# A change to a kernel

A Trainium2 kernel in raw Bass. Each change is traced through the code before it is run; then its result is given, and at the end why.

## The inputs

From the reference program:

~~~python
D_MODEL = 1024
BATCH = 1
SEQ = 256
DEPTH = 1
HEAD_DIM = 64
SB_HEADS = 8
DIL_GROUPS = ((128, 1), (512, 4), (2048, 16))
DIL_HEADS_PER_GROUP = 4
N_DIL_GROUPS = len(DIL_GROUPS)
DIL_HEADS = DIL_HEADS_PER_GROUP * N_DIL_GROUPS
SB_WIDTH = SB_HEADS * HEAD_DIM
DIL_WIDTH = DIL_HEADS * HEAD_DIM
DIL_OUT_WIDTH = DIL_HEADS_PER_GROUP * HEAD_DIM
IN_COLS = 3 * SB_WIDTH + 3 * DIL_WIDTH + 2 * D_MODEL
Q_BLOCK = 128
ROPE_THETA = 10000.0
PEER_HEADS = 8
PEER_NKEYS = 128
PEER_EXPERTS = PEER_NKEYS * PEER_NKEYS
PEER_QDIM = 256
PEER_HALF = PEER_QDIM // 2
PEER_TOPK = 16
PEER_TOKEN_CHUNK = 128
N_MOD = 6
EPS = 1e-6
PLE_DIM = 256
SGU_CHUNK = 128
SGU_GROUPS = 8
SGU_WIDTH = D_MODEL
SGU_GROUP_DIM = SGU_WIDTH // SGU_GROUPS
ATT_HEADS = 16
ATT_WIDTH = ATT_HEADS * HEAD_DIM
MOBA_BLOCK = 256
MOBA_TOPK = 3
Q_CHUNK = 64
REL_BUCKETS = 32
REL_MAX_DIST = 1024
D_FF = 4 * D_MODEL
SPLITS = (SGU_WIDTH, SGU_WIDTH, ATT_WIDTH, ATT_WIDTH, ATT_WIDTH, D_MODEL, D_MODEL)
def setup_inputs(seed=0):
    out = dict(first_inputs(seed))
    for name, value in second_inputs(seed + 1).items():
        if name != "x":
            out[name + "_2"] = value
    return out
def setup_inputs(seed=0):
    import zlib
    import numpy as np
    out = dict(_drawn_inputs(seed))
    spreads = {}
    factors = {'b_ada': 5.446,
     'g_mix': 8.0,
     'g_ffn': 6.124,
     'ln_v_g_2': 4.943,
     'ln_v_b_2': 8.0,
     'norm_ple_g_2': 26.278}
    for name, (base, spread) in spreads.items():
        noise = np.random.default_rng([zlib.crc32(name.encode()), seed]).standard_normal(out[name].shape)
        drawn = base * np.exp(spread * noise) if base else spread * noise
        out[name] = __import__('jax').numpy.asarray(drawn.astype(out[name].dtype))
    for name, factor in factors.items():
        out[name] = (out[name] * factor).astype(out[name].dtype)
    return out
~~~

## The kernel

This version passes the check below. Parts that the changes do not touch are left out, as marked.

~~~python
from contextlib import ExitStack
import numpy as np
import concourse.bass as bass
from concourse import mybir
F32 = mybir.dt.float32
U32 = mybir.dt.uint32
ALU = mybir.AluOpType
ACT = mybir.ActivationFunctionType
AX = mybir.AxisListType
P = 128
T, D = 256, 1024
TT, KC = T // P, D // P
HD = 64
# ... lines 14 to 25 left out
SCALE = HD ** -0.5
GELU_A, GELU_C = 0.044715, float(np.sqrt(2.0 / np.pi))
# ... lines 28 to 34 left out
BY_TENSOR = (2, 0, 2) + 9 * (0,)
CHUNKS = (0, 2, 1, 3) + tuple(range(4, 12))
NTH = {ch: n for n, ch in enumerate(CHUNKS)}
ARENA = 28964
BANKS = ("M0", "M1", "SA", "S0", "S1", "T0", "T1", "OT")
VECTORS = ("c", "g_mix", "g_ffn", "g_final", "norm_mix_g_2", "norm_ffn_g_2", "norm_ple_g_2", "norm_final_g_2")
STICKS = [(s, j) for lo in (0, 2) for s in ("sq", "sk") for j in (lo, lo + 1)]
FIRST = list(STICKS)
FIRST += [("sv", j) for j in range(SB_PAIRS)]
FIRST += [(s, x) for x in range(6) for s in ("dq", "dk")]
# ... lines 45 to 54 left out
WINDOW = {name: w for w, (name, _) in enumerate(GROUPS)}
# ... lines 56 to 74 left out
    by = "DVE" if by_vector(n) else "PE"
# ... lines 76 to 101 left out
SLOT, BEFORE = {}, {}
loads, held = [0] * RING, [None] * RING
order = list(range(RING))
for n, name in enumerate(FIRST):
# ... lines 106 to 122 left out
LAST = ((("ple0", 0, 512), ("ple1", 512, 1024)), (("ple0", 0, 512), ("ple1", 512, 768), ("ple1b", 768, 1024)))
class Steps:
    def __init__(self, sem):
        self.sem, self.n, self.reg, self.per, self.at = sem, 0, None, 0, 0
    def tick(self):
        self.n += 1
        return self.sem
# ... lines 130 to 136 left out
def build(nc, A, K, out):
    with ExitStack() as ctx:
        def sb(name, shape, dt=F32):
            return ctx.enter_context(nc.sbuf_tensor(name, shape, dt))
        def sem(name):
            return ctx.enter_context(nc.semaphore(name))
# ... lines 143 to 146 left out
        xT = sb("xT", [P, KC, T])
        hT = sb("hT", [P, KC, T])
        tmp = sb("tmp", [P, KC, T])
        merged = sb("merged", [P, KC, T])
        roots = sb("roots", [P, 2, T])
# ... lines 152 to 156 left out
        col = {n: vecT[:, KC * i:KC * (i + 1)] for i, n in enumerate(VECTORS)}
# ... lines 158 to 164 left out
        iota = sb("iota", [P, TOPK])[:, :]
        arena = sb("arena", [P, ARENA])
        carved = [0]
        def carve(*shape, dt=F32):
            n = int(np.prod(shape))
            ap = arena[:, carved[0]:carved[0] + n]
            carved[0] += n
            assert carved[0] <= ARENA, carved[0]
            if dt is not F32:
                ap = ap.bitcast(dt)
            if len(shape) == 2:
                ap = ap.rearrange("p (a b) -> p a b", b=shape[1])
            elif len(shape) == 3:
                ap = ap.rearrange("p (a b c) -> p a b c", b=shape[1], c=shape[2])
            return ap
        at_gate = carved[0]
        gate = carve(TT * KC, 2, P)
        qs, ks = carve(SB_PAIRS, T), carve(SB_PAIRS, T)
        vs = carve(TT, SBW)
        at_dil = carved[0]
        roped = carve(DIL_G * DIL_HP, 2, T)
        vd = carve(TT, DILW)
        osb, odl = carve(SB_PAIRS, T), carve(DIL_HP, T)
        mark = carved[0]
        zm, ez, sp = carve(2, 512), carve(2, 512), carve(2, 512)
        carved[0] = mark
# ... lines 191 to 203 stand in the diff
        dg = carve(8, P)
        mark = carved[0]
        ada_sum = carve(3, 512)
        carved[0] = mark
        qT = carve(4, P)
        s16 = carve(2, TOPK)
        i16 = carve(2, TOPK, dt=U32)
        i16f = carve(2, TOPK)
        cand, cand_w = carve(TOPK, TOPK), carve(TOPK * TOPK)
        hot = carve(2 * TOPK, TOPK)
        pos = carve(TOPK, dt=U32)
        pos_ab = carve(2, TOPK, dt=U32)
        pos_f = carve(2, TOPK)
        pick = carve(2, TOPK)
# ... lines 218 to 228 left out
        tile_merged = merged[:, 0:4, :].rearrange("p a t -> p (a t)").rearrange("p (c t) -> p c t", t=P)
        h_rows = [h_rows0, merged[:, 4:8, :].rearrange("p a t -> p (a t)")]
        row_slots = [own_rows[:, n, :] for n in range(OWN)]
        row_slots += [b[:, :, :].rearrange("p c t -> p (c t)") for b in (tmp, merged)]
        row_slots += [ring[:, n:n + 2, :, :].rearrange("p s c n -> p (s c n)") for n in range(0, VR, 2)]
        ada_slots = [arena[:, lo:lo + KC * 512].rearrange("p (c n) -> p c n", n=512)
                     for lo in (at_rows, at_rows + KC * 512, at_gate, at_dil)]
# ... lines 236 to 255 left out
        rel1 = carve(AH, T)
# ... lines 257 to 261 left out
        z2 = merged[:, 0:2, :].rearrange("p a t -> p (a t)")
        sq2 = merged[:, 2:4, :].rearrange("p a t -> p (a t)")
# ... lines 264 to 267 left out
        ps = {b: None for b in BANKS}
# ... lines 269 to 273 left out
        ps["T0"], ps["T1"] = twin[:, 0:512], twin[:, 512:1024]
        ps["OT"] = ctx.enter_context(nc.psum_tensor("ps_OT", [P, 512], F32))[:, :]
        done = {b: sem(f"done_{b}") for b in BANKS}
        free = {b: sem(f"free_{b}") for b in BANKS}
        claims = {b: 0 for b in BANKS}
        use = {}
        quarter_done = {}
        tile_in = [sem(f"tile_in{s}") for s in range(RING)]
        vec_in, ident_in, x_in, key_in, const_in, const2_in = (
            sem(n) for n in ("vec_in", "ident_in", "x_in", "key_in", "const_in", "const2_in"))
        ada_in = [sem(f"ada_in{s}") for s in range(4)]
        ada_used, ada_ready, mod_ready = sem("ada_used"), sem("ada_ready"), sem("mod_ready")
        setup_done, silu_half, silu_ready = sem("setup_done"), sem("silu_half"), sem("silu_ready")
        sq_ready = sem("sq_ready")
# ... lines 288 to 294 stand in the diff
        rows_in = [sem(f"rows_in{s}") for s in range(ROW_SLOTS)]
        dotted, v_used, v_added = sem("dotted"), sem("v_used"), sem("v_added")
        act_arg, act_tanh, wgt_ready, diag_ready = sem("act_arg"), sem("act_tanh"), sem("wgt_ready"), sem("diag_ready")
        w_used = sem("w_used")
        tables_in, mask_in, sgu_ready = sem("tables_in"), sem("mask_in"), sem("sgu_ready")
        diag2_ready, vec_a_in, vec_b_in = sem("diag2_ready"), sem("vec_a_in"), sem("vec_b_in")
        x_sum, root_3, x_mid, root_4, r4_ready = (sem(n) for n in ("x_sum", "root_3", "x_mid", "root_4", "r4_ready"))
        gelu_sq, gelu_arg, gelu_th, gelu_done = (sem(n) for n in ("gelu_sq", "gelu_arg", "gelu_th", "gelu_done"))
        ln_mean, ln_root, v_normed = sem("ln_mean"), sem("ln_root"), sem("v_normed")
        soft_max, soft_exp, soft_inverse = sem("soft_max"), sem("soft_exp"), sem("soft_inverse")
        gate_th, gate_used, merged2 = sem("gate_th"), sem("gate_used"), sem("merged2")
        x_out2, x_ff2, root_6, r6_ready = sem("x_out2"), sem("x_ff2"), sem("root_6"), sem("r6_ready")
        ple_th, ple_used, x_ple, last_sq, r7_ready = (sem(n) for n in ("ple_th", "ple_used", "x_ple", "last_sq", "r7_ready"))
        sum_ready, root_7 = sem("sum_ready"), sem("root_7")
        o_gained, o_ready = sem("o_gained"), sem("o_ready")
        rel1_in = sem("rel1_in")
        out_done = sem("out_done")
        dve_step, act_step = sem("dve_step"), sem("act_step")
        def last_tanh(lo, hi):
            return z2 if hi <= 512 else sq2[:, lo - 512:hi - 512]
# ... lines 315 to 321 left out
        def produced(name):
            bank, n = use[name]
            return done[bank], n + 1
        def emptied(name):
            bank, n = use[name]
            return free[bank], n + 1
        def released(name):
            return free[use[name][0]]
# ... lines 330 to 341 left out
        def _(pe):
            mm = nc.tensor.matmul
            projections = [0]
            def claim(bank, name):
                n = claims[bank]
                claims[bank] += 1
                use[name] = (bank, n)
                if n > 0:
                    pe.wait_ge(free[bank], n)
                return ps[bank]
            def claim_m(name):
                projections[0] += 1
                return claim(f"M{(projections[0] + 1) % 2}", name)
            def finish(m, name):
                m.then_inc(done[use[name][0]], 1)
# ... lines 357 to 360 left out
            def both_tiles(name):
                bank = claim_m(name)
                w = tile(name)
                for c in range(KC):
                    m = mm(bank[:, 0:T], w[:, c, :], hT[:, c, :], start=c == 0, stop=c == KC - 1)
                finish(m, name)
            def stick_half(i, half):
                name, b, lo = STICKS[i], ("M0", "M1", "T0", "T1")[i // 2], i % 2 * T
# ... lines 369 to 372 left out
                for c in range(4 * half, 4 * half + 4):
                    if i == 0:
                        pe.wait_ge(h_norm1, c + 1)
                    m = mm(ps[b][:, lo:lo + T], w[:, c, :], hT[:, c, :], start=i % 2 == c == 0, stop=i % 2 == 1 and c == KC - 1)
                if half == i % 2 == 1:
                    finish(m, name)
            def values(name, tt, tiles):
# ... lines 380 to 382 left out
                lo, n = SLOT[tiles[0]][0], len(tiles)
                for c in range(KC):
                    m = mm(bank[:, 0:n * P], hT[:, c, tile_tok(tt)], ring[:, lo:lo + n, c, :],
                           start=c == 0, stop=c == KC - 1)
                finish(m, name)
            def ada_columns(ch):
                bank = claim("S0" if ch in (0, 1, 10) else "S1", ("ada", ch))
                if ch < 4:
                    pe.wait_ge(ada_in[ch], 16)
                    for b in range(BY_TENSOR[ch]):
                        for c in range(KC):
                            mm(bank[:, b:b + 1], ada_slots[ch][:, c, b * P:(b + 1) * P], silu_c[:, 1, c:c + 1],
                               start=c == 0, stop=c == KC - 1)
                pe.wait_ge(ada_ready, NTH[ch] + 1)
                for b in range(BY_TENSOR[ch], 4):
                    m = mm(bank[:, b:b + 1], ada_sum[:, NTH[ch] % 3, b * P:(b + 1) * P], ones[:, 0:1],
                           start=True, stop=True)
                finish(m, ("ada", ch))
            def head_rows(hh):
                return slice(HD * (hh % 2), HD * (hh % 2) + HD)
            def stick_scores0():
# ... lines 404 to 406 left out
                banks = claim("SA", ("score0", 0)), claim("S0", ("score0", 1))
                for j in range(SB_PAIRS):
                    for g in range(2):
                        r = head_rows(g)
                        m = mm(banks[g][:, j * P:(j + 1) * P], ks[r, j, 0:P], qs[r, j, 0:P], start=True, stop=True)
                        if j == SB_PAIRS - 1:
                            finish(m, ("score0", g))
            def stick_sums0(g):
                bank = claim(f"T{g}", ("sums0", g))
                pe.wait_ge(stick_sp, g + 1)
                finish(mm(bank, tri, sp[:, g, :], start=True, stop=True), ("sums0", g))
            def stick_out0():
                bank = claim("OT", "stick0")
                pe.wait_ge(*emptied(("sv", 0)))
                for g in range(2):
                    r = head_rows(g)
                    pe.wait_ge(stick_p, g + 1)
                    for j in range(SB_PAIRS):
                        h = 2 * j + g
                        m = mm(bank[r, j * P:(j + 1) * P], vs[:, 0, h * HD:(h + 1) * HD], ez[:, g, j * P:(j + 1) * P],
                               start=True, stop=True)
                finish(m, "stick0")
            def stick_scores1(g):
                r = head_rows(g)
                for b, keys, name in (("S0", 0, "score1k0"), ("S1", 1, "score1k1")):
                    bank = claim(b, (name, g))
                    for j in range(SB_PAIRS):
                        m = mm(bank[:, j * P:(j + 1) * P], ks[r, j, tile_tok(keys)], qs[r, j, P:T], start=True, stop=True)
                    finish(m, (name, g))
            def stick_sums1(g):
                old, new = claim("SA", ("sums1k0", g)), claim("S1", ("sums1k1", g))
                pe.wait_ge(stick_sp, 2 + g + 1)
                mm(old, tri, sp[:, 0, :], start=True, stop=False)
                finish(mm(old, ones[:, :], sp[:, 1, :], start=False, stop=True), ("sums1k0", g))
                finish(mm(new, tri, sp[:, 1, :], start=True, stop=True), ("sums1k1", g))
            def stick_out1(g):
                bank = claim("OT", ("stick1", g))
                r = head_rows(g)
                pe.wait_ge(*emptied(("lsv", 1)))
                pe.wait_ge(stick_p, 2 + g + 1)
                for j in range(SB_PAIRS):
                    h = 2 * j + g
                    for keys in range(2):
# ... lines 450 to 460 stand in the diff
                bank = claim(("SA", "S0")[h], ("dil0", i, h))
                pe.wait_ge(roped_ready, pair(i, DIL_G - 1) + 1)
                r = head_rows(h)
                for g in range(DIL_G):
                    x = pair(i, g)
                    m = mm(bank[:, g * P:(g + 1) * P], roped[r, x, 0, 0:P], roped[r, x, 1, 0:P], start=True, stop=True)
                finish(m, ("dil0", i, h))
            def dil_turn0(i, h):
                bank = claim(f"T{h}", ("turn0", i, h))
                pe.wait_ge(dil_p, 2 * i + h + 1)
                for g in range(DIL_G):
                    m = nc.tensor.transpose(bank[:, g * P:(g + 1) * P], sd[:, h, g * P:(g + 1) * P], ident[:, :])
                finish(m, ("turn0", i, h))
            def dil_out0(i):
                bank = claim("OT", ("dilo0", i))
                pe.wait_ge(*emptied(("dvB", 0)))
                for h in range(2):
                    r = head_rows(h)
                    pe.wait_ge(*emptied(("turn0", i, h)))
                    for g in range(DIL_G):
                        at = (2 * g + i) * P + h * HD
                        m = mm(bank[r, 0:P], vd[:, 0, at:at + HD], pt[:, h, g * P:(g + 1) * P],
                               start=g == 0, stop=g == DIL_G - 1)
                finish(m, ("dilo0", i))
            def dil_scores1(i, h):
                low, high = claim("S0", ("dil1a", i, h)), claim("S1", ("dil1b", i, h))
                r = head_rows(h)
                for g in range(DIL_G):
                    x = pair(i, g)
                    bank = low[:, g * T:(g + 1) * T] if g < 2 else high[:, 0:T]
                    m = mm(bank, roped[r, x, 0, P:T], roped[r, x, 1, :], start=True, stop=True)
                    if g > 0:
                        finish(m, (("dil1a", "dil1b")[g - 1], i, h))
            def dil_turn1(i, h):
                pe.wait_ge(dil_p, 4 + 2 * i + h + 1)
                for part, b in enumerate(("SA", "S0")):
                    bank = claim(b, ("turn1", i, h, part))
# ... lines 498 to 500 left out
                    finish(m, ("turn1", i, h, part))
            def dil_out1(i):
                bank = claim("OT", ("dilo1", i))
                pe.wait_ge(*emptied(("dvB", 1)))
                pe.wait_ge(*emptied(("ldvA", 1)))
                for h in range(2):
# ... lines 507 to 509 left out
                    for g in range(DIL_G):
                        at = (2 * g + i) * P + h * HD
                        for keys in range(2):
                            n = 2 * g + keys
                            m = mm(bank[r, 0:P], vd[:, keys, at:at + HD], pt[:, h, n * P:(n + 1) * P],
                                   start=n == 0, stop=n == 5)
                finish(m, ("dilo1", i))
            def tile_gate(t, name):
                bank = claim_m(name)
                w = tile(name)
                for c in range(KC):
                    m = mm(bank[:, 0:P], w[:, c, :], hT[:, c, tile_tok(t)], start=c == 0, stop=c == KC - 1)
                finish(m, name)
            def branches(t, c):
# ... lines 524 to 528 left out
                for n in range(4):
                    mm(bank[:, 0:P], w[:, n, :], osb[:, n, tile_tok(t)], start=n == 0, stop=n == 3)
                for n in range(2):
                    m = mm(bank[:, P:2 * P], w[:, 4 + n, :], odl[:, n, tile_tok(t)], start=n == 0, stop=n == 1)
                finish(m, (f"br{t}", c))
            def out1(t, k):
                bank = claim_m((f"out{t}", k))
                w = tile((f"out{t}", k))
                for c in range(KC):
                    if k == 0:
                        pe.wait_ge(merged_tile, KC * t + c + 1)
                    m = mm(bank[:, 0:P], w[:, c, :], tile_merged[:, c, :], start=c == 0, stop=c == KC - 1)
                finish(m, (f"out{t}", k))
            def tile_norm(bank, name, nth):
                b = claim(bank, name)
                for c in range(KC):
                    pe.wait_ge(sq_ready, KC * nth + c + 1)
                    m = mm(b[:, 0:P], ones[:, :], squares[:, c, :], start=c == 0, stop=c == KC - 1)
                finish(m, name)
            def norm_part(c):
                pe.wait_ge(sq_ready, KC + c + 1)
                m = mm(ps["SA"][:, 0:P], ones[:, :], squares[:, c, :], start=c == 0, stop=c == KC - 1)
                if c == KC - 1:
                    finish(m, ("norm2", 0))
            def turn_rows(t, half, b):
                bank = claim(b, ("rows", t, half))
# ... lines 555 to 558 left out
                finish(m, ("rows", t, half))
            def query(u, half):
                t, h = divmod(u, NH)
                name = (f"q{u}", half)
                bank = claim_m(name) if u < NH + 2 else claim("SA", name)
                w = tile(name)
                for c in range(KC):
                    if u in (0, NH) and half == 0:
                        pe.wait_ge(h_norm2, KC * t + c + 1)
                    m = mm(bank[:, 0:P], w[:, c, :], hT[:, c, tile_tok(t)], start=c == 0, stop=c == KC - 1)
                finish(m, (f"q{u}", half))
            def scores(u):
                bank = claim("OT", ("sub", u))
                for half in range(2):
                    pe.wait_ge(*emptied((f"q{u}", half)))
                    m = mm(bank[:, half * NK:(half + 1) * NK], qT[:, 2 * (u % 2) + half, :],
                           keysT[:, 2 * head_of(u) + half, :], start=True, stop=True)
                finish(m, ("sub", u))
            def half_scores(half):
                name = ("sub", 0, half)
                bank = claim(("OT", "T0")[half], name)
                pe.wait_ge(*emptied(("q0", half)))
                finish(mm(bank[:, 0:NK], qT[:, half, :], keysT[:, half, :], start=True, stop=True), name)
            def accumulate(n):
# ... lines 583 to 587 left out
                if first:
                    claim("T0", ("y", t, 0))
                    claim("T1", ("y", t, 1))
                pe.wait_ge(diag_ready, i + 1)
                pe.wait_ge(*landed_rows(n))
                low = mm(twin[:, 0:512], dg[:, i % 8, :], down_row(n)[:, 0:512], start=first, stop=last)
                high = mm(twin[:, 512:1024], dg[:, i % 8, :], down_row(n)[:, 512:1024], start=first, stop=last)
                if last:
                    finish(low, ("y", t, 0))
                    finish(high, ("y", t, 1))
# ... lines 598 to 601 left out
            def turn_x(t, half):
                bank = claim(("S0", "S1")[half], ("xrows", t, half))
# ... lines 604 to 607 left out
                finish(m, ("xrows", t, half))
            def spread_gt2(half):
                bank = claim(("S0", "S1")[half], ("gt2", half))
                pe.wait_ge(diag2_ready, 1)
                m = mm(bank, ones[:, :], gt2_diag[:, 4 * half:4 * half + 4, :], start=True, stop=True)
                finish(m, ("gt2", half))
# ... lines 614 to 616 left out
            bank = claim("SA", "norm1")
            for c in range(KC):
                pe.wait_ge(sq_ready, c + 1)
                m = mm(bank[:, 0:T], ones[:, :], tmp[:, c, :], start=c == 0, stop=c == KC - 1)
            finish(m, "norm1")
# ... lines 622 to 624 left out
                stick_half(i, 0)
                if i == 4:
                    ada_columns(1)
            ada_columns(3)
            for i in range(len(STICKS)):
                stick_half(i, 1)
                if i == 5:
                    ada_columns(4)
            pe.wait_ge(const_in, 2 * 16)
            stick_scores0()
            values(("sv", 0), 0, [("sv", j) for j in range(SB_PAIRS)])
            stick_sums0(0)
            stick_sums0(1)
            both_tiles(("dq", 0))
# ... lines 639 to 670 stand in the diff
            ada_columns(8)
            for c in range(KC):
                tile_gate(0, ("ga", c))
                tile_gate(0, ("gb", c))
                if c == 0:
                    dil_scores0(1, 0)
                    dil_scores0(1, 1)
                elif c == 2:
                    ada_columns(9)
                    dil_turn0(1, 0)
                    dil_turn0(1, 1)
                elif c == 3:
                    dil_out0(1)
            for c in range(KC):
                branches(0, c)
            for k in range(KC):
                out1(0, k)
                if k == 1:
                    claim("SA", ("norm2", 0))
# ... lines 690 to 698 left out
            for half in range(2):
                turn_rows(0, half, f"T{half}")
# ... lines 701 to 763 left out
            def turn(t, name, sources):
                bank = claim(turned(t, turns[0]), name)
                turns[0] += 1
                for n, src in enumerate(sources):
                    m = nc.tensor.transpose(bank[:, n * P:(n + 1) * P], src, ident[:, :])
                finish(m, name)
# ... lines 770 to 772 left out
            def quarter(t, n, bank, left, first, last, name):
                w = tile((f"w{t}", n)).rearrange("p c n -> p (c n)").rearrange("p (c n) -> p c n", n=512)
                for c in range(2):
                    m = mm(bank, left[c], w[:, c, :], start=first and c == 0, stop=last and c == 1)
                if last:
                    finish(m, name)
# ... lines 779 to 783 left out
            def last_half(number):
                for name, lo, hi in LAST[1][1:]:
                    bank = claim_m((name, 1))
                    for q in range(4):
                        w = tile(("w1", number + q)).rearrange("p c n -> p (c n)").rearrange("p (c n) -> p c n", n=512)
                        for c in range(2):
                            m = mm(bank[:, 0:hi - lo], h_b[:, 2 * q + c, :], w[:, c, lo - 512:hi - 512],
                                   start=q + c == 0, stop=q + c == 4)
                    finish(m, (name, 1))
            def second_scores(t, a):
# ... lines 794 to 796 left out
                banks = claim("S0", ("s", t, a, 0)), claim("S1", ("s", t, a, 1))
                for jj in range(2):
                    for g in range(2):
                        r = head_rows(g)
                        m = mm(banks[g][:, jj * W:(jj + 1) * W], q2T[r, 2 * a + jj, :], k2T[r, 2 * a + jj, 0:W],
                               start=True, stop=True)
                        if jj == 1:
                            finish(m, ("s", t, a, g))
# ... lines 805 to 809 left out
            def second_out(t, a):
                p = (p0, p1)[t][:, a % 2, :]
                bank = claim("SA", ("o", t, a))
# ... lines 813 to 818 left out
                for g in range(2):
                    for jj in range(2):
                        i, h = 2 * g + jj, 2 * jj + g
                        at = a * 256 + h * HD
                        for keys in range(t + 1):
                            n = i * (t + 1) + keys
                            m = mm(bank[:, h * HD:(h + 1) * HD], p[:, n * P:(n + 1) * P], v_att[:, keys, at:at + HD],
                                   start=keys == 0, stop=keys == t)
                finish(m, ("o", t, a))
            def mix(t, half):
                bank = claim("SA", ("mix", t, half))
# ... lines 830 to 832 left out
                for n in range(4):
                    g = 4 * half + n
                    m = mm(bank[:, n * P:(n + 1) * P], sguT[:, g, :], sgu_v[:, g * P:(g + 1) * P], start=True, stop=True)
                finish(m, ("mix", t, half))
# ... lines 837 to 874 left out
            def second_block(t, step):
# ... lines 876 to 885 left out
                for w, (name, count) in enumerate(GROUPS):
# ... lines 887 to 939 left out
        def _(eng):
            eng.dma_start(vecT[:, :], K["vecT"]).then_inc(vec_in, 16)
            eng.dma_start(xT[:, :, :].rearrange("p c t -> p (c t)"), A["x"]).then_inc(x_in, 16)
            for dst, n in ((tri, "tri"), (stick_neg, "stick_neg")):
                eng.dma_start(dst, K[n]).then_inc(const_in, 16)
            def source(name):
# ... lines 946 to 948 left out
                if what in ("dq", "dk"):
                    i, g = divmod(n, DIL_G)
                    return w_in_v[:, 12 + 6 * ("dq", "dk").index(what) + 2 * g + i, :]
# ... lines 952 to 962 left out
            def first_tiles(lo, hi):
                for name in FIRST[lo:hi]:
# ... lines 965 to 975 left out
                    eng.wait_ge(v_added, rows["DVE"])
                elif held is None:
                    return
                elif held[0] in ("w0", "w1") and isinstance(quarter_done[held], int):
                    eng.wait_ge(w_used, quarter_done[held])
                elif held[0] in ("w0", "w1"):
                    eng.wait_ge(*produced(quarter_done[held]))
                else:
                    eng.wait_ge(*produced(last_use(held)))
            eng.wait_ge(ada_in[0], 16)
            first_tiles(0, 1)
            eng.wait_ge(ada_in[2], 16)
            first_tiles(1, 3)
            eng.wait_ge(ada_in[1], 16)
# ... lines 990 to 996 stand in the diff
            first_tiles(12, FIRST.index(("q9", 0)))
            eng.wait_ge(*produced(("out1", KC - 1)))
            eng.wait_ge(h_norm2, TT * KC)
            eng.dma_start(sgu_mask, K["sgu_mask"]).then_inc(mask_in, 16)
            eng.dma_start(sguT.rearrange("p a b -> p (a b)"), A["w_sgu_spatial_2"]).then_inc(mask_in, 16)
            eng.dma_start(pT[:, :, :].rearrange("p a b -> p (a b)"), A["p_2"]).then_inc(tables_in, 16)
            eng.dma_start(rel0.rearrange("p a b -> p (a b)"), A["rel0"]).then_inc(tables_in, 16)
            eng.dma_start(bsT, A["b_sgu_spatial_2"]).then_inc(tables_in, 16)
            eng.dma_start(vec_a, A["g_final"].partition_broadcast(P)).then_inc(vec_a_in, 16)
            eng.dma_start(vec_b, A["ln_v_g_2"].partition_broadcast(P)).then_inc(vec_b_in, 16)
            first_tiles(FIRST.index(("q9", 0)), ALONE - 12)
            for n in range(VR):
                first_tiles(ALONE + 4 + n, ALONE + 5 + n)
# ... lines 1010 to 1048 left out
        def _(act):
            st = Steps(act_step)
            F = nc.scalar.activation
            def copy(name, dst, width=T):
                act.wait_ge(*produced(name))
                F(dst, ps[use[name][0]][:, 0:width], ACT.Copy).then_inc(released(name), 1)
            def own():
                act.wait_ge(st.sem, st.now())
# ... lines 1057 to 1066 left out
            def stick_take(name, r, t):
                act.wait_ge(*produced(name))
                F(osb[r, :, tile_tok(t)], ps["OT"][r, :].rearrange("p (j t) -> p j t", t=P), ACT.Copy)\
                    .then_inc(free["OT"], 1)
            def stick_old(g):
                act.wait_ge(*produced(("score1k0", g)))
                F(zm[:, 0, :], ps["S0"], ACT.Copy, scale=SCALE).then_inc(free["S0"], 1)
# ... lines 1074 to 1093 left out
            def dil_take(t, i):
                act.wait_ge(*produced((f"dilo{t}", i)))
                F(odl[:, i, tile_tok(t)], ps["OT"][:, 0:P], ACT.Copy).then_inc(free["OT"], 1)
# ... lines 1097 to 1115 left out
            def score_take(u):
                act.wait_ge(*produced(("sub", u)))
                F(sub[:, u % 3].rearrange("p a n -> p (a n)"), ps["OT"][:, 0:2 * NK], ACT.Copy).then_inc(free["OT"], 1)
# ... lines 1119 to 1143 left out
            act.wait_ge(x_in, 16)
            for c in range(KC):
                F(tmp[:, c, :], xT[:, c, :], ACT.Square).then_inc(sq_ready, 1)
            act.wait_ge(*produced("norm1"))
            F(rt[:, :], ps["SA"][:, 0:T], ACT.Sqrt, bias=eps, scale=1.0 / D).then_inc(free["SA"], 1)
            for c in range(KC):
                if c % 4 == 0:
                    act.wait_ge(scaled, c // 4 + 1)
                F(hT[:, c, :], tmp[:, c, :], ACT.Identity, bias=mod[0][:, c:c + 1], scale=gain[:, 0, c:c + 1])\
                    .then_inc(h_norm1, 1)
            def stick_copy(i):
                copy(STICKS[i], (qs, ks)[i // 2 % 2][:, i // 4 * 2:i // 4 * 2 + 2, :].rearrange("p j t -> p (j t)"), 2 * T)
            def dil_raw(x):
                if x > 1:
# ... lines 1158 to 1163 stand in the diff
                stick_soft0(g)
            copy(("sv", 0), vs[:, 0, :], SBW)
            for g in range(2):
                stick_prob0(g)
            dil_raw(0)
            stick_take("stick0", slice(0, P), 0)
            for x in range(1, 5):
                dil_raw(x)
            for h in range(2):
                dil_expo(0, 0, h)
            dil_raw(5)
            for h in range(2):
                dil_scale(0, 0, h)
            copy(("dvA", 0), vd[:, 0, 0:512], 512)
# ... lines 1178 to 1182 left out
            for c in range(KC):
                for s, name in enumerate((("ga", c), ("gb", c))):
# ... lines 1185 to 1213 left out
            for s, (what, c) in enumerate(late_gates(-1)[0:2]):
                gate_tile(1, s, c, (what, c))
            def beside(phase, k):
# ... lines 1217 to 1221 left out
                elif at == (-1, 9):
                    stick_take(("stick1", 0), slice(0, HD), 1)
# ... lines 1224 to 1228 left out
                elif at == (0, 5):
                    stick_take(("stick1", 1), slice(HD, P), 1)
# ... lines 1231 to 1300 left out
            def root(src, dst, signal, bias):
                F(col2[:, dst:dst + 1], col2[:, src:src + 1], ACT.Sqrt, bias=bias, scale=1.0 / D).then_inc(signal, 1)
# ... lines 1303 to 1314 left out
            def scaled_copy(name, t, dst):
                act.wait_ge(*produced((name, t)))
                F(dst, ps[use[(name, t)][0]], ACT.Copy, scale=col2[:, R4:R4 + 1]).then_inc(released((name, t)), 1)
            def turned(name, dst):
                act.wait_ge(*produced(name))
                F(dst, ps[use[name][0]].rearrange("p (c t) -> p c t", t=P), ACT.Copy).then_inc(released(name), 1)
# ... lines 1321 to 1451 left out
            def ple_tanh(t, part):
                name, lo, hi = LAST[t][part]
                act.wait_ge(r6_ready, t + 1)
                act.wait_ge(*produced((name, t)))
                F(last_tanh(lo, hi), ps[use[(name, t)][0]][:, 0:hi - lo], ACT.Tanh, scale=col2[:, R6H:R6H + 1])\
# ... lines 1457 to 1459 left out
            def last_squares(t, part):
                _, lo, hi = LAST[t][part]
                act.wait_ge(x_ple, 2 * t + part + 1)
                square_sum(t, x_tok[:, t, lo:hi], v_att[:, 1, lo:hi], X7_SQ + part).then_inc(last_sq, 1)
            def second_block(t, step):
# ... lines 1465 to 1474 left out
                for w, (name, count) in enumerate(GROUPS):
# ... lines 1476 to 1508 left out
        def _(dve):
            st = Steps(dve_step)
            V = nc.vector
            def own():
                dve.wait_ge(st.sem, st.now())
            def ada_chunk(ch):
                lo = BY_TENSOR[ch] * P
                a = ada_sum[:, NTH[ch] % 3, lo:]
# ... lines 1517 to 1520 left out
                for c in range(KC):
                    w = slot[:, c, lo:]
# ... lines 1523 to 1540 left out
            def masked(n):
                return stick_neg.unsqueeze(1).broadcast_to([P, n, P])
# ... lines 1543 to 1553 left out
            def stick_less0(g):
                dve.wait_ge(*produced(("sums0", g)))
                V.tensor_tensor(zm[:, g, :], zm[:, g, :], ps[f"T{g}"], ALU.subtract).then_inc(released(("sums0", g)), 1)
# ... lines 1557 to 1564 left out
                dve.wait_ge(*emptied(("score1k1", g)))
                dve.sem_inc(stick_z, 1)
            def stick_soft1(g):
                dve.wait_ge(stick_ln, 2 + g + 1)
                V.scalar_tensor_tensor(sp, zm, 0.0, ez, ALU.max, ALU.add).then_inc(stick_sp, 1)
            def stick_less1(g):
                dve.wait_ge(*produced(("sums1k0", g)))
                V.tensor_tensor(zm[:, 0, :], zm[:, 0, :], ps["SA"], ALU.subtract).then_inc(released(("sums1k0", g)), 1)
                dve.wait_ge(*produced(("sums1k1", g)))
                V.tensor_tensor(zm[:, 1, :], zm[:, 1, :], ps["S1"], ALU.subtract).then_inc(released(("sums1k1", g)), 1)
                dve.wait_ge(*emptied(("sums1k0", g)))
                dve.wait_ge(*emptied(("sums1k1", g)))
                dve.sem_inc(stick_d, 1)
            def turn_pair(x):
# ... lines 1579 to 1591 stand in the diff
                dve.wait_ge(*produced(("dil0", i, h)))
                V.scalar_tensor_tensor(sd[:, h, 0:384], bank[:, 0:384], SCALE, dil_neg[:, 0:384], ALU.mult, ALU.add)\
                    .then_inc(released(("dil0", i, h)), 1)
                dve.wait_ge(*emptied(("dil0", i, h)))
                V.tensor_reduce(dil_neg_max[:, h:h + 1], sd[:, h, 0:384], AX.X, ALU.max, negate=True).then_inc(dil_max, 1)
            def dil_mask1(i, h):
                for part, (name, lo, hi) in enumerate((("dil1a", 0, 512), ("dil1b", 512, 768))):
                    dve.wait_ge(*produced((name, i, h)))
                    V.scalar_tensor_tensor(sd[:, h, lo:hi], ps[f"S{part}"][:, 0:hi - lo], SCALE,
                                           dil_neg[:, 384 + lo:384 + hi], ALU.mult, ALU.add)\
                        .then_inc(released((name, i, h)), 1)
                dve.wait_ge(*emptied(("dil1a", i, h)))
                dve.wait_ge(*emptied(("dil1b", i, h)))
                V.tensor_reduce(dil_neg_max[:, h:h + 1], sd[:, h, 0:768], AX.X, ALU.max, negate=True).then_inc(dil_max, 1)
# ... lines 1606 to 1631 left out
            def tile_scale(t):
                tile_inverse(("norm2", t), t)
                for half in range(2):
                    cs = slice(4 * half, 4 * half + 4)
                    V.tensor_tensor(squares[:, cs, :], xT[:, cs, tile_tok(t)],
                                    rstd[:, tile_tok(t)].unsqueeze(1).broadcast_to([P, 4, P]), ALU.mult).then_inc(scaled, 1)
# ... lines 1638 to 1653 left out
            def route_best(u):
                own()
                V.tensor_copy(i16f, i16).then_inc(st.tick(), 1)
                V.tensor_tensor(cand, s16[:, 0, :].unsqueeze(2).broadcast_to([P, TOPK, TOPK]),
                                s16[:, 1, :].unsqueeze(1).broadcast_to([P, TOPK, TOPK]), ALU.add).then_inc(st.tick(), 1)
                top16(best[:, u % 2, :], pos, cand.rearrange("p a b -> p (a b)"), cand_w)
            def route_index(u):
# ... lines 1661 to 1667 left out
                V.tensor_tensor(hot, pos_f.rearrange("p a k -> p (a k)").unsqueeze(2).broadcast_to([P, 2 * TOPK, TOPK]),
                                iota.unsqueeze(1).broadcast_to([P, 2 * TOPK, TOPK]), ALU.is_equal).then_inc(st.tick(), 1)
                own()
                for half in range(2):
                    part = hot[:, half * TOPK:(half + 1) * TOPK, :]
                    V.tensor_tensor(part, part, i16f[:, half, :].unsqueeze(1).broadcast_to([P, TOPK, TOPK]), ALU.mult)\
# ... lines 1674 to 1718 left out
            def norm_half(half):
                cs = slice(4 * half, 4 * half + 4)
                V.tensor_tensor(tmp[:, cs, :], xT[:, cs, :], rstd[:, :].unsqueeze(1).broadcast_to([P, 4, T]), ALU.mult)\
# ... lines 1722 to 1733 left out
            norm_half(1)
            ada_chunk(1)
            ada_bias(1)
            ada_chunk(3)
            ada_bias(3)
            gain_half(1)
            dve.wait_ge(const_in, 2 * 16)
            ada_chunk(4)
            ada_bias(4)
            for g in range(2):
                stick_mask0(g)
            for g in range(2):
                stick_soft0(g)
            for g in range(2):
# ... lines 1748 to 1754 stand in the diff
            turn_pair(2)
            ada_bias(6)
            ada_chunk(7)
            turn_pair(3)
            dve.wait_ge(*emptied("stick0"))
            for h in range(2):
                dil_mask0(0, h)
            for h in range(2):
                dil_inverse(0, 0, h)
            turn_pair(4)
            ada_bias(7)
            ada_chunk(8)
            turn_pair(5)
            ada_bias(8)
# ... lines 1769 to 1792 left out
            def beside(phase, k):
# ... lines 1794 to 1826 left out
                elif at == (6, 13):
                    dve.wait_ge(mask_in, 2 * 16)
                    V.tensor_tensor(sguT, sguT, sgu_mask.unsqueeze(1).broadcast_to([P, KC, P]), ALU.mult)\
# ... lines 1830 to 1903 left out
            def turned(name, dst, gains):
                dve.wait_ge(*produced(name))
                V.tensor_tensor(dst, ps[use[name][0]].rearrange("p (c t) -> p c t", t=P),
                                gains.unsqueeze(2).broadcast_to([P, 4, P]), ALU.mult).then_inc(released(name), 1)
            def half_turned(name, t, half, dst, gains):
                cs = slice(4 * half, 4 * half + 4)
                turned((name, t, half), dst[:, cs, :], col[gains][:, cs])
            def both_turned(name, t, dst, gains):
                for half in range(2):
                    half_turned(name, t, half, dst, gains)
# ... lines 1914 to 1962 left out
            def second_take(t, a):
# ... lines 1964 to 1966 left out
                V.tensor_tensor(y_b[:, a * 256:(a + 1) * 256].rearrange("p (h d) -> p h d", d=HD),
                                ps["SA"][:, 0:256].rearrange("p (h d) -> p h d", d=HD),
                                soft_inv[:, 4 * a:4 * a + 4].unsqueeze(2).broadcast_to([P, 4, HD]), ALU.mult)\
# ... lines 1970 to 2014 left out
            def ple_add(t, part):
                _, lo, hi = LAST[t][part]
                th, xs = last_tanh(lo, hi), x_tok[:, t, lo:hi]
                dve.wait_ge(ple_th, 2 * t + part + 1)
                dve.wait_ge(*emptied((f"plp{lo // 512}", t)))
                V.scalar_tensor_tensor(th, th, 1.0, ple[:, lo:hi], ALU.add, ALU.mult).then_inc(st.tick(), 1)
# ... lines 2021 to 2094 left out
            def second_block(t, step):
# ... lines 2096 to 2109 left out
                for w, (name, count) in enumerate(GROUPS):
# ... lines 2111 to 2116 left out
                for part in range(1, len(LAST[t])):
                    ple_add(t, part)
                    if part == len(LAST[t]) - 1:
                        _, lo, hi = LAST[t][part]
                        dve.wait_ge(x_ple, 2 * t + part + 1)
                        V.scalar_tensor_tensor(v_att[:, 1, lo:hi], x_tok[:, t, lo:hi], 1.0, x_tok[:, t, lo:hi], ALU.mult, ALU.mult,
# ... lines 2123 to 2134 left out
            places = iter(range(LEAD + QUARTERS))
            def gather_step():
                place = next(places)
                if has_turn(place):
                    gather_turn(NH * TOPK + place)
            def no_step():
                pass
            second_block(0, gather_step)
            second_block(1, no_step)
def shape_constants():
    f = np.float32
    p, t = np.arange(P), np.arange(T)
    half = HD // 2
    inv = (f(10000.0) ** (-np.arange(half, dtype=f) / f(half))).astype(f)
# ... lines 2149 to 2161 stand in the diff
    ok = [[(d >= 0) & (d <= w) & (d % r == 0) for w, r in zip(DIL_WIN, DIL_RATE)] for d in (dist0, dist1)]
    K["dil_neg"] = np.concatenate([np.where(m, 0, NEG) for part in ok for m in part], 1).astype(f)
    K["sgu_mask"] = (p[:, None] <= p[None, :]).astype(f)
    K["iota"] = np.broadcast_to(np.arange(TOPK), (P, TOPK)).astype(f)
    return {n: np.ascontiguousarray(a) for n, a in K.items()}
def rel_index():
    d = (P + np.arange(P))[:, None] - np.arange(T)[None, :]
    n = np.maximum(d, 0)
    f = np.float32
    exact = NBUCK // 2
    large = exact + (np.log(np.maximum(n, exact).astype(f) / f(exact)) / f(np.log(1024 / exact)) * f(exact)).astype(np.int32)
    bucket = np.where(n < exact, n, np.minimum(large, NBUCK - 1))
    return np.where(d >= 0, bucket, NBUCK)
def column_tiles(w, width=P):
# ... lines 2176 to 2180 left out
def lay_out(inputs):
    x = {n: np.asarray(v) for n, v in inputs.items()}
    vectors = [x[n].reshape(KC, P) for n in VECTORS] + [x.pop("b_ada")[0].reshape(6 * KC, P)]
    vec = np.concatenate(vectors, 0).T
# ... lines 2185 to 2188 left out
    x["x"] = x["x"][0].reshape(T, KC, P).transpose(2, 1, 0).reshape(P, KC * T)
    x["peer_uv"] = np.concatenate([x.pop("peer_u")[0], x.pop("peer_v")[0]], 1)
    x["p_2"] = x["p_2"][0, 0].reshape(T, 2, P).transpose(2, 1, 0).reshape(P, 2 * T)
    x["peer_keys"] = x["peer_keys"][0].transpose(3, 0, 1, 2).reshape(P, 2 * NH * NK)
    x["w_sgu_spatial_2"] = x["w_sgu_spatial_2"][0].transpose(2, 0, 1).reshape(P, KC * P)
    table = np.concatenate([x.pop("rel_bias_2"), np.full((1, AH), NEG, np.float32)], 0)
    rel = table[rel_index()].transpose(0, 2, 1)
    x["rel0"] = rel[:, :, P:].reshape(P, AH * P)
    x["rel1"] = rel.reshape(P, AH * T)
    x["b_sgu_spatial_2"] = x["b_sgu_spatial_2"][0].T
# ... lines 2199 to 2203 left out
    x["w_br"] = column_tiles(np.concatenate([x.pop("w_sb_o")[0], x.pop("w_dil_o")[0]], 0))
# ... lines 2205 to 2210 left out
    x["w_second"] = np.concatenate(parts, 0)
    return x, vec
def kernel(**inputs):
# ... lines 2214 to 2216 left out
    arrays, A, K = {}, {}, {}
    laid, vec = lay_out(inputs)
    for name, value in laid.items():
        arrays[f"in_{name}"] = np.ascontiguousarray(value)
        A[name] = nc.dram_tensor(f"in_{name}", arrays[f"in_{name}"].shape, F32, kind="ExternalInput").ap()
    constants = shape_constants()
    constants["vecT"] = vec
    for name, value in constants.items():
        arrays[f"const_{name}"] = np.ascontiguousarray(value)
        K[name] = nc.dram_tensor(f"const_{name}", value.shape, F32, kind="ExternalInput").ap()
    out = nc.dram_tensor("out", (1, T, D), F32, kind="ExternalOutput").ap()
    build(nc, A, K, out)
    r = run(nc, [arrays], core_ids=[0])
    return r.results[0]["out"]
~~~

## The check

Each version is built for the chip and then run in the instruction-level simulator with its race detector on. The run must end, and the outputs must be finite and agree with the reference within bounds. A version can fail by a data race, a semaphore race, a deadlock, NaN or inf, wrong values, a read of memory that it has not written, or a refusal by the build. The simulator fills memory that was never written with NaN and refuses most reads of bytes that still belong to an earlier tile.

## Change 1, to the kernel above

~~~diff
--- before.py
+++ after.py
@@ -191,13 +191,14 @@
         sd, pt = carve(2, 768), carve(2, 768)
         stick_neg = carve(P)
         dil_neg = carve(DIL_G * 384)
-        tri, rot = carve(P), carve(P)
+        tri = carve(P)
         mark = carved[0]
         cosT, sinT = carve(T), carve(T)
         carved[0] = mark
         branch = carve(2, 2 * P)
         raw = tmp[:, 0:4, :].rearrange("p (a s) t -> p a s t", s=2)
         rope_a, rope_b = tmp[:, 4:6, :], tmp[:, 6:8, :]
+        swapped = merged[:, 4:8, :].rearrange("p (a s) t -> p a s t", s=2)
         at_rows = carved[0]
         own_rows = carve(OWN, 2 * D)
         h_rows0 = carve(D)
@@ -288,7 +289,7 @@
         scaled, h_norm1, h_norm2 = sem("scaled"), sem("h_norm1"), sem("h_norm2")
         stick_z, stick_e, stick_ln, stick_sp, stick_d, stick_p = (
             sem(n) for n in ("stick_z", "stick_e", "stick_ln", "stick_sp", "stick_d", "stick_p"))
-        roped_ready = sem("roped_ready")
+        roped_ready, swapped_in = sem("roped_ready"), [sem(f"swapped_in{n}") for n in range(2)]
         dil_max, dil_exp, dil_inv, dil_p = sem("dil_max"), sem("dil_exp"), sem("dil_inv"), sem("dil_p")
         merged_tile, x_out1 = sem("merged_tile"), sem("x_out1")
         idx_ready, best_ready, gate_exp = sem("idx_ready"), sem("best_ready"), sem("gate_exp")
@@ -450,11 +451,6 @@
                         m = mm(bank[r, j * P:(j + 1) * P], vs[:, keys, h * HD:(h + 1) * HD],
                                ez[:, keys, j * P:(j + 1) * P], start=keys == 0, stop=keys == 1)
                 finish(m, ("stick1", g))
-            def rotate(x):
-                for s, kind in enumerate(("dq", "dk")):
-                    bank = claim(f"T{s}", ("rot", x, s))
-                    pe.wait_ge(*emptied((kind, x)))
-                    finish(mm(bank[:, 0:T], rot, raw[:, x % 2, s, :], start=True, stop=True), ("rot", x, s))
             def pair(i, g):
                 return DIL_G * i + g
             def dil_scores0(i, h):
@@ -639,32 +635,25 @@
             both_tiles(("dk", 0))
             stick_out0()
             ada_columns(5)
-            pe.wait_ge(const2_in, 5 * 16)
             both_tiles(("dq", 1))
             both_tiles(("dk", 1))
-            rotate(0)
             both_tiles(("dq", 2))
             both_tiles(("dk", 2))
-            rotate(1)
             both_tiles(("dq", 3))
             both_tiles(("dk", 3))
-            rotate(2)
             ada_columns(6)
             both_tiles(("dq", 4))
             both_tiles(("dk", 4))
-            rotate(3)
             pe.wait_ge(ident_in, 16)
             dil_scores0(0, 0)
             dil_scores0(0, 1)
             both_tiles(("dq", 5))
             both_tiles(("dk", 5))
-            rotate(4)
             ada_columns(7)
             four, two = [("dv", n) for n in range(4)], [("dv", n) for n in (4, 5)]
             values(("dvA", 0), 0, four)
             dil_turn0(0, 0)
             values(("dvB", 0), 0, two)
-            rotate(5)
             dil_turn0(0, 1)
             values(("dvB", 1), 1, two)
             dil_out0(0)
@@ -990,7 +979,7 @@
             first_tiles(3, 6)
             eng.wait_ge(ada_in[3], 16)
             first_tiles(6, 12)
-            for dst, n in ((rot, "rot"), (cosT, "cos"), (sinT, "sin"), (dil_neg, "dil_neg"), (iota, "iota")):
+            for dst, n in ((cosT, "cos"), (sinT, "sin"), (dil_neg, "dil_neg"), (iota, "iota")):
                 eng.dma_start(dst, K[n]).then_inc(const2_in, 16)
             eng.dma_start(ident[:, :], K["ident"]).then_inc(ident_in, 16)
             eng.dma_start(keysT[:, :, :].rearrange("p a b -> p (a b)"), A["peer_keys"]).then_inc(key_in, 16)
@@ -1158,6 +1147,11 @@
                     act.wait_ge(roped_ready, x - 1)
                 copy(("dq", x), raw[:, x % 2, 0, :])
                 copy(("dk", x), raw[:, x % 2, 1, :])
+                act.wait_ge(*emptied(("dq", x)))
+                act.wait_ge(*emptied(("dk", x)))
+                for lo in range(0, P, HD // 2):
+                    to = lo + HD // 2 if lo % HD == 0 else lo - HD // 2
+                    act.dma_start(swapped[to:to + HD // 2, x % 2], raw[lo:lo + HD // 2, x % 2]).then_inc(swapped_in[x % 2], 16)
             for i in range(0, len(STICKS), 2):
                 stick_copy(i)
             for g in range(2):
@@ -1579,13 +1573,13 @@
                 if x > 0:
                     dve.wait_ge(roped_ready, x)
                 for s in range(2):
-                    dve.wait_ge(*produced(("rot", x, s)))
-                    V.tensor_tensor(rope_b[:, s, :], ps[f"T{s}"][:, 0:T], sinT, ALU.mult).then_inc(free[f"T{s}"], 1)
+                    dve.wait_ge(*emptied((("dq", "dk")[s], x)))
                 V.tensor_tensor(rope_a, raw[:, x % 2], cosT.unsqueeze(1).broadcast_to([P, 2, T]), ALU.mult)\
                     .then_inc(st.tick(), 1)
-                own()
-                for s in range(2):
-                    dve.wait_ge(*emptied(("rot", x, s)))
+                dve.wait_ge(swapped_in[x % 2], 4 * 16 * (x // 2 + 1))
+                V.tensor_tensor(rope_b, swapped[:, x % 2], sinT.unsqueeze(1).broadcast_to([P, 2, T]), ALU.mult)\
+                    .then_inc(st.tick(), 1)
+                own()
                 V.tensor_tensor(roped[:, x], rope_a, rope_b, ALU.add).then_inc(roped_ready, 1)
             def dil_mask0(i, h):
                 bank = ps[use[("dil0", i, h)][0]]
@@ -1748,7 +1742,7 @@
                 stick_less0(g)
             ada_chunk(5)
             ada_bias(5)
-            dve.wait_ge(const2_in, 5 * 16)
+            dve.wait_ge(const2_in, 4 * 16)
             turn_pair(0)
             ada_chunk(6)
             turn_pair(1)
@@ -2149,13 +2143,7 @@
     ang = (t.astype(f)[:, None] * inv[None, :]).astype(f)
     K = {"ident": np.eye(P, dtype=f), "tri": (p[:, None] >= p[None, :]).astype(f),
          "cos": np.cos(ang).astype(f).T[p % half], "sin": np.sin(ang).astype(f).T[p % half]}
-    rot = np.zeros((P, P), f)
-    for j in range(P):
-        if j % HD < half:
-            rot[j + half, j] = -1
-        else:
-            rot[j - half, j] = 1
-    K["rot"] = rot
+    K["sin"] *= np.where(p % HD < half, -1, 1).astype(f)[:, None]
     before = np.where(p[:, None] < p[None, :], 0, NEG)
     K["stick_neg"] = before.astype(f)
     dist0, dist1 = p[:, None] - p[None, :], P + p[:, None] - t[None, :]
~~~

### Trace

1. Hunks in order.
 - Arena: `rot` (128 words) goes. A view `swapped` over `merged[:, 4:8, :]` appears, shaped [P, 2, 2, 256].
 - Semaphores: two `swapped_in` are added.
 - PE: `rotate` is removed with its T0/T1 claims, its waits on the dq/dk copies, its six calls, and `pe.wait_ge(const2_in, 5 * 16)`.
 - Constant loader: four DMAs now increment `const2_in` instead of five.
 - ACT `dil_raw`: two waits and four SBUF-to-SBUF DMAs are added.
 - DVE `turn_pair`: the product with sine reads `swapped` instead of PSUM.
 - DVE: the wait becomes `const2_in` at 4*16.
 - Constants: the sign moves from the `rot` matrix into `sin`.

2. Does the arithmetic stay the same? The old matmul gave out[j] = sum over k of rot[k, j] * raw[k]. That is -raw[j+32] for j % 64 < 32 and +raw[j-32] otherwise. The new loop has lo = 0, 32, 64, 96. For lo = 0, `lo % HD == 0` gives to = 32; lo = 32 gives to = 0; lo = 64 gives 96; lo = 96 gives 64. So swapped[0:32] = raw[32:64] and swapped[32:64] = raw[0:32], and likewise in the upper half. All 128 partitions are written. The factor `np.where(p % HD < half, -1, 1)` has half = 32, so rows 0-31 and 64-95 get -sin. The products match for j = 0, 40, 70 and 127. `K["sin"]` comes from the index `[p % half]`, which makes a fresh writable (128, 256) array, and the factor is (128, 1) float32. Both shape and dtype hold.

3. Are the DMA operands legal? `raw[lo:lo + 32, x % 2]` is [32, 2, 256] with partitions in dim 0 only, and `swapped[to:to + 32, x % 2]` has the same shape. The later dims stay inside one partition's row: merged words 1024 to 2047 and tmp words 0 to 1023. Dtypes are equal and there is no accumulate or transpose. The Trainium skill page on DMA lets ACT issue plain copies through HWDGE. Each DMA has few descriptors. Source and destination are different tensors.

4. Can a DMA read `raw` before the ACT copy has landed? Queue order would not suffice. The code has `act.wait_ge(*emptied(("dq", x)))` and the same for dk. `copy` increments `released(name)` on completion of the activation. `emptied` is `free[bank], n + 1`, and `claim` makes each later use wait for the previous release, so the count cannot be reached by a later copy. That ordering is present for each DMA.

5. Do the `swapped_in` counts identify the right transfers? The skill's DMA page warns that transfers sharing a semaphore can fill each other's count.
 - x = 0: four DMAs bring swapped_in[0] to 64, and the wait is 4*16*(0//2+1) = 64, the sum of everything issued.
 - x = 1: the other semaphore, 64.
 - x = 2: increments start only after `act.wait_ge(roped_ready, x - 1)`, which is 1. roped_ready 1 is raised by the add of pair 0, after DVE passed the 64 wait. The next wait is 128.
 - x = 5: swapped_in[1] waits for 64*3 = 192; its third batch follows roped_ready 4, and pair 3 consumed 128 by then.
 Every wait asks for the full total issued, so no partial combination satisfies it.

6. Buffer reuse. At x = 2, ACT overwrites raw[0]; the pair 0 DMAs read raw[0], and the rope_a product reads it too. The DMA reads ended before swapped_in reached 64, the product ended before `own()`, and both precede roped_ready 1. The x = 2 DMAs overwrite swapped[0]; its DVE read is the rope_b product, whose `st.tick()` is inside the same `own()`. Pair 5 follows the same chain through roped_ready 4.

7. DVE hazards inside `turn_pair`. rope_a and rope_b are both written with ticks, then `own()` waits for both before the add. At x = 1, overwriting them needs the pair 0 add finished, which `dve.wait_ge(roped_ready, x)` gives. The raw read waits for dq and dk emptied. At x = 0, rope_a and rope_b lie in tmp[:, 4:8], which ACT read to build hT. PE's dq matmuls come after the h_norm1 waits, and the dq copy follows those matmuls, so that read is over. The rope_b product has two SBUF inputs, both from partition 0, so no quadrant mismatch exists.

8. Who else owns `merged[:, 4:8]` at this time? The printed users are `tile_merged` (blocks 0:4), `h_rows[1]`, the row slot, and z2/sq2 in the second part. The row uses belong to the routing phase, behind norm2, which follows the branches and all six pairs. DVE has read every swapped byte before pair 5's roped_ready, which `dil_scores0(1, ...)` waits for. Lines 1517 to 1540 of the adaLN chunks are partly left out; the printed part names ada_sum and the ada slots only.

9. Removed PE waits: did something else lean on them? const2_in covered rot on PE. dil_neg, cosT, sinT and iota are DVE operands, and DVE waits for 64 before `turn_pair(0)`, the sum of the four DMAs. ident keeps `pe.wait_ge(ident_in, 16)`. M banks are protected by `claim`, and roped by `roped_ready` in `dil_scores0`. T0/T1 now pass from sums0 to turn0; `stick_less0` releases them, and the claim counters are formed at build time, so counts follow.

10. Does a cycle form?
 - Pair 0: ACT copies, issues DMAs and moves on. DVE passes ada 5, whose PE columns precede dq1, then runs pair 0.
 - x = 2: ACT waits for roped_ready 1, which needs no later PE work. PE's dq3/dk3 need the M banks from raw 2, which follows.
 - `ada_columns(6)` needs ada_chunk(6), ahead of turn_pair(1) on DVE; ada_bias(6) then finds its columns.
 - raw 4 needs roped_ready 3. dil_scores0(0, .) also needs 3 and supplies dil_mask0, which supplies dil_expo on ACT.
 - raw 5 needs roped_ready 4, raised before dil_mask0 on DVE. DVE's pair 4 needs raw 4 only, already issued before dil_expo.
 - Pair 5 needs dq5/dk5, which PE issues before `ada_columns(7)`; ada_chunk(7) precedes turn_pair(3).
 No wait points backwards.

11. Space. The first part's at_rows was 18432 words and becomes 18304. own_rows, h_rows0, dg and ada_sum, and the two ada slots built on at_rows, shift together. `branch` (512 words) still covers cosT and sinT (512). The second part's carving (lines 236 to 255) is left out, so whether any of its early loads came within 128 words of own_rows cannot be seen. The total falls. Two semaphores are added; RING and ROW_SLOTS are not printed, so the semaphore total cannot be formed.

12. Weighing. No printed line gives a fault. The riskiest new access is the cross-partition DMA from raw to swapped, read by DVE and then overwritten two pairs later. It is closed by `dve.wait_ge(swapped_in[x % 2], 4 * 16 * (x // 2 + 1))` together with ACT's wait on roped_ready. What remains is the unseen carving and any unseen early user of merged. The forecast is a pass.

Verdict before the run: it passes the check (chance of passing: 84 in 100).

### Result

The version passed the check. It also gave the right result on a Trainium2 chip.

## Why change 1 passed

A near version failed with a semaphore race:

~~~text
SemaphoreRace: DVE (I-8006) waits for semaphore $155 swapped_in >= 64, which can be met by Activation (I-6105) (incremented it to 16), Activation (I-6106) (incremented it to 32), Activation (I-6107) (incremented it to 48), Activation (I-6108) (incremented it to 64) and also by Activation (I-6107) (incremented it to 48), Activation (I-6108) (incremented it to 64), Activation (I-6117) (incremented it to 80), Activation (I-6118) (incremented it to 96): on hardware the wait may pass after either.
~~~

From that version to this one:

~~~diff
--- before.py
+++ after.py
@@ -290,5 +290,5 @@
         stick_z, stick_e, stick_ln, stick_sp, stick_d, stick_p = (
             sem(n) for n in ("stick_z", "stick_e", "stick_ln", "stick_sp", "stick_d", "stick_p"))
-        roped_ready, swapped_in = sem("roped_ready"), sem("swapped_in")
+        roped_ready, swapped_in = sem("roped_ready"), [sem(f"swapped_in{n}") for n in range(2)]
         dil_max, dil_exp, dil_inv, dil_p = sem("dil_max"), sem("dil_exp"), sem("dil_inv"), sem("dil_p")
         merged_tile, x_out1 = sem("merged_tile"), sem("x_out1")
@@ -1152,5 +1152,5 @@
                 for lo in range(0, P, HD // 2):
                     to = lo + HD // 2 if lo % HD == 0 else lo - HD // 2
-                    act.dma_start(swapped[to:to + HD // 2, x % 2], raw[lo:lo + HD // 2, x % 2]).then_inc(swapped_in, 16)
+                    act.dma_start(swapped[to:to + HD // 2, x % 2], raw[lo:lo + HD // 2, x % 2]).then_inc(swapped_in[x % 2], 16)
             for i in range(0, len(STICKS), 2):
                 stick_copy(i)
@@ -1577,5 +1577,5 @@
                 V.tensor_tensor(rope_a, raw[:, x % 2], cosT.unsqueeze(1).broadcast_to([P, 2, T]), ALU.mult)\
                     .then_inc(st.tick(), 1)
-                dve.wait_ge(swapped_in, 4 * 16 * (x + 1))
+                dve.wait_ge(swapped_in[x % 2], 4 * 16 * (x // 2 + 1))
                 V.tensor_tensor(rope_b, swapped[:, x % 2], sinT.unsqueeze(1).broadcast_to([P, 2, T]), ALU.mult)\
                     .then_inc(st.tick(), 1)
~~~

The weak point is the count on which DVE reads `swapped`. In `dil_raw` only the wait under `if x > 1:` makes ACT wait for DVE to finish an earlier pair, and no ACT wait printed between x = 0 and x = 1 is for the first DMAs, so the four DMAs of x = 0 and the four of x = 1 can be in flight together, each adding 16.

The near version put all eight on one semaphore and waited for `4 * 16 * (x + 1)`, which is 64 at x = 0. Its message says that I-6105 to I-6108 can meet that 64, and so can I-6107, I-6108, I-6117 and I-6118. The second set leaves out two of the first four transfers; I-6117 and I-6118 bring the count to 80 and 96, so they are the fifth and sixth transfers, the first two of x = 1. DVE could then multiply stale `swapped` rows.

The decisive rule is in the DMA skill page: DMAs finish independently, and where those in flight on one semaphore can fill each other's count before a wait, it advises one semaphore per in-flight slot. The message agrees.

Here `.then_inc(swapped_in[x % 2], 16)` separates x = 0 from x = 1. The next user of semaphore 0 is x = 2, behind `act.wait_ge(roped_ready, x - 1)`, here 1. That increment comes from the add of pair 0, after DVE passed 64. Each wait, 64, 128 and 192, therefore equals the total its semaphore could have received. The same chain protects reuse of `raw` and `swapped`, since the add follows `own()` over both products.

The trace in hindsight. The forecast was right. Step 5 decided it: per-slot totals of 64, 128 and 192, with x = 2 held behind roped_ready 1. Steps 4 and 6 close the source read and the buffer reuse. Steps 8 and 11 rested partly on left-out lines: early users of `merged`, the second part's carving, and the semaphore total. The build, the simulator pass and the right chip result settle that those places cause no failure here. Step 5 did not spell out that no wait between x = 0 and x = 1 covers the first four DMAs, which is why two semaphores are needed.

To carry over. When an engine's matmul is replaced by several DMAs per round into alternating slots, check whether the next round can be issued before the wait for this one passes and before this round's increments have arrived; if so, give each slot its own semaphore and confirm that every increment a wait does not count is ordered after that wait or after the increments it counts.
